# A change to a kernel

A Trainium2 kernel in Tile. Each change is traced through the code before it is run; then its result is given, and at the end why.

## The inputs

From the reference program:

~~~python
D_MODEL = 1024
BATCH = 1
SEQ = 256
DEPTH = 2
N_EVEN = (DEPTH + 1) // 2
N_ODD = DEPTH // 2
A_QK_DIM = 64
A_V_DIM = 2 * A_QK_DIM
A_WIDTH = D_MODEL // 2
A_HEADS = A_WIDTH // A_V_DIM
ROPE_DIM = A_QK_DIM // 4
ROPE_THETA = 500000.0
Q_BLOCK = 128
B_WIDTH = D_MODEL // 2
B_HEADS = 8
B_HEAD_DIM = B_WIDTH // B_HEADS
CONV_WIDTH = 4
LRU_C = 8.0
IN_WIDTH = 3 * A_WIDTH + 2 * B_WIDTH
POOL_WINDOWS = (2, 4, 8, 16)
POOL_GROUPS = len(POOL_WINDOWS)
POOL_GROUP_DIM = D_MODEL // POOL_GROUPS
FFN_DIM = 2816
N_EXPERTS = 8
TOP_K = 2
EXPERT_DIM = 3584
NORM_EPS = 1e-6
SUBLN_EPS = 1e-5
kernel_name = "hybrid_diffattn_rglru_pool_moe"
~~~

The reference program's inputs, by name, type and shape:

~~~text
x: float32 [1, 256, 1024]
ln_mix_even: float32 [1, 1024]
w_in_even: float32 [1, 1024, 2560]
lam_q1: float32 [1, 64]
lam_k1: float32 [1, 64]
lam_q2: float32 [1, 64]
lam_k2: float32 [1, 64]
subln_g: float32 [1, 128]
conv_w: float32 [1, 4, 512]
conv_b: float32 [1, 512]
rg_wa: float32 [1, 8, 64, 64]
rg_ba: float32 [1, 8, 64]
rg_wx: float32 [1, 8, 64, 64]
rg_bx: float32 [1, 8, 64]
rg_lam: float32 [1, 512]
w_out_even: float32 [1, 1024, 1024]
ln_ffn_even: float32 [1, 1024]
ffn_wg: float32 [1, 1024, 2816]
ffn_wu: float32 [1, 1024, 2816]
ffn_wd: float32 [1, 2816, 1024]
ln_mix_odd: float32 [1, 1024]
pool_w: float32 [1, 4, 256, 256]
pool_scale: float32 [1, 1024]
ln_ffn_odd: float32 [1, 1024]
router_w: float32 [1, 1024, 8]
moe_wg: float32 [1, 8, 1024, 3584]
moe_wu: float32 [1, 8, 1024, 3584]
moe_wd: float32 [1, 8, 3584, 1024]
final_g: float32 [1024]
~~~

## The kernel

This version passes the check below. Parts that the changes do not touch are left out, as marked.

~~~python
import math
from contextlib import ExitStack
import numpy as np
import concourse.bass as bass
import concourse.tile as tile
from concourse import mybir
from concourse._compat import with_exitstack
F32 = mybir.dt.float32
F32R = mybir.dt.float32r
BF16 = mybir.dt.bfloat16
I32 = mybir.dt.int32
AF = mybir.ActivationFunctionType
OP = mybir.AluOpType
AX = mybir.AxisListType
P = 128
S = 256
D = 1024
KD = D // P
NT = S // P
W = 2048
# ... lines 21 to 23 left out
E = 8
ED = 3584
C0, C1 = 64, 32
CAP = C0 + C1
EP = ED // 512
WINDOWS = (2, 4, 8, 16)
NEG = -1.0e30
RA, RB, HB = 5, 5, 5
# ... lines 32 to 36 left out
C_MASK, C_TRI, C_ONE, C_IOTA, C_ROPE, C_BAND = 0, 128, 256, 384, 512, 576
NB = 3 * 4 * P
C_END = C_BAND + NB
Q_LNE, Q_LNF, Q_LNO, Q_LNR, Q_SUB, Q_CW, Q_CB, Q_BA, Q_BX, Q_LAM = 0, 8, 16, 24, 32, 33, 49, 53, 57, 61
Q_ID = 65
# ... lines 42 to 45 left out
def hybrid_kernel(ctx, tc, x, cst, prm, row, gate, rtr, w_in, w_out, w_gu, w_dn, w_pool, m_gu, m_dn, out):
# ... lines 47 to 49 left out
    keep = ctx.enter_context(tc.tile_pool(name="keep", bufs=1))
    raws = ctx.enter_context(tc.tile_pool(name="raws", bufs=RA))
    halves = ctx.enter_context(tc.tile_pool(name="halves", bufs=HB))
    ps_ctx = ExitStack()
    ps = ps_ctx.enter_context(tc.tile_pool(name="ps", bufs=1, space=bass.MemoryType.PSUM))
    def bank(tag, name):
        return ps.tile([P, 512], F32, tag=tag, name=name, bufs={"acc": 4, "gu": 3, "tp": 1}[tag])
    h = keep.tile([P, NT, D], F32, name="h")
    cs = keep.tile([P, C_BAND], F32, name="cs")
# ... lines 59 to 61 left out
    ident = pr[:, Q_ID:Q_ID + P]
# ... lines 63 to 66 left out
    act.activation(warm, warm, AF.Copy)
    def keep_warm(n, src):
        b = bank("gu", "warm")
        for _ in range(n):
            pe.matmul(b[:, 0:src.shape[-1]], src[:, 0:P], src, start=True, stop=True)
# ... lines 72 to 74 left out
    for c in range(FC + 1):
        if c < FC:
            order += [("gu", w_gu[2 * c]), ("gu", w_gu[2 * c + 1])]
# ... lines 78 to 80 left out
    N = E * EP
    for n in range(N + 1):
        if n < N:
# ... lines 84 to 87 left out
    raw, split, at = {}, {}, {"load": 0, "piece": 0}
    slots = [(raws, None)] * RA
    class Two:
        def __init__(self):
            self.t = [halves.tile([P, W // 2], F32, tag=t_, name="two" + t_) for t_ in ("hi", "lo")]
        def tile(self, *a, **k):
            return self.t
# ... lines 95 to 97 left out
        def tile(self, *a, **k):
            return self.t
    def more_slots(new):
        slots[:0] = [(s_, None) for s_ in new]
    def load_to(n):
        while at["load"] < min(n, len(order)):
            i = at["load"]
            r = slots.pop(0)[0]
            if hasattr(r, "tile"):
                slots.append((r, i))
                r = r.tile([P, W], F32, tag="raw", name=f"raw{i}")
            cut = 2 if i < 2 or isinstance(r, list) else 4 if i == len(order) - 1 else 1
            for a in range(cut):
                if i == 0 and a:
                    sp.dma_start(h[:, :, 512:1024], x.rearrange("(t p) d -> p t d", p=P)[:, :, 512:1024])
                s_ = slice(a * W // cut, (a + 1) * W // cut)
                sp.dma_start(r[a] if isinstance(r, list) else r[:, s_], order[i][1][:, s_])
            raw[i] = r
            at["load"] += 1
    def load_free():
        while slots[0][1] is None or slots[0][1] in used or (slots[0][1], 1) in split:
# ... lines 119 to 123 left out
    def split_half(i, a, eng=None):
        if i >= MOE0 or (i, a) in split:
            return
        s_ = slice(a * W // 2, (a + 1) * W // 2)
        r = raw[i][:, s_]
        hi, lo = split[i, a] = [halves.tile([P, W // 2], F32R, tag=tag, name=f"{tag}{i}{a}") for tag in ("hi", "lo")]
        eng = eng or (pool if on_pool(i, a) else dve)
        act.activation(hi, r, AF.Copy)
        eng.tensor_tensor(lo, r, hi.bitcast(F32), op=OP.subtract)
    def blocks(i, width):
        n = W // 2 // width
        return lambda b: [lambda u=u: split[i, b // n][u][:, b % n * width:(b % n + 1) * width] for u in range(2)]
    def run_parts(parts, splits, jobs, eng):
        for q, mms in enumerate(parts):
# ... lines 138 to 143 left out
            for dst, l, r, start, stop in mms:
                l, r = (v_() if callable(v_) else v_ for v_ in (l, r))
                pe.matmul(dst, l, r, start=start, stop=stop)
    def run_piece(products, jobs=None, when=(0, 2), eng=None, parts=4):
# ... lines 148 to 151 left out
        n = len(mms) // parts
        load_free()
        lead = 2 * i + 4
        run_parts([mms[q * n:(q + 1) * n] for q in range(parts)], {q: [divmod(lead + a, 2)] for a, q in enumerate(when)},
# ... lines 156 to 164 left out
    def halve(dh, dl, src, scale=None):
        if scale is None:
            act.activation(dh, src, AF.Copy)
            dve.tensor_sub(dl, src, dh.bitcast(F32))
        else:
            act.activation(dh, src, AF.Copy, scale=scale)
            dve.scalar_tensor_tensor(dl, src, scale, dh.bitcast(F32), op0=OP.mult, op1=OP.subtract)
    nwt = keep.tile([P, 2, 8], F32, name="nwt")
    def rstd_steps(dst, v_):
        t_ = nwt[:, 1, 0:v_.shape[-1]]
        return [lambda: dve.tensor_scalar(dst.bitcast(I32), v_.bitcast(I32), -0.5, float(0x5F1FFFF9), op0=OP.mult, op1=OP.add),
                lambda: dve.scalar_tensor_tensor(t_, dst, -0.703952253, dst, op0=OP.mult, op1=OP.mult),
                lambda: dve.tensor_mul(t_, t_, v_),
                lambda: dve.scalar_tensor_tensor(dst, t_, 0.703952253 * 2.38924456, dst, op0=OP.add, op1=OP.mult),
                lambda: dve.scalar_tensor_tensor(t_, dst, HALLEY, dst, op0=OP.mult, op1=OP.mult),
                lambda: dve.tensor_mul(t_, t_, v_),
# ... lines 181 to 183 left out
    rs = keep.tile([P, NT], F32, name="rs")
    idb = keep.tile([P, P], BF16, name="idb")
    def squares(j, ts=range(NT), src=h):
        for t in ts:
            act.activation(junk, src[:, t, j * 512:(j + 1) * 512], AF.Square, scale=1.0 / 32, accum_out=ssq[:, t, j:j + 1])
    def rs_steps():
        v_ = nwt[:, 0, 0:NT]
        return [lambda: dve.scalar_tensor_tensor(v_, ssq[:, :, 0], 1e-6, ssq[:, :, 1], op0=OP.add, op1=OP.add)] + rstd_steps(rs, v_)
    def finish_rs():
        for step in rs_steps():
            step()
    def new_xt(name):
        return [keep.tile([P, KD, S], F32R, tag="x" + p, name=name + p, bufs=2) for p in "hl"]
    def transpose_pair(kk, tag="gu"):
        b = bank(tag, f"xt{kk}").rearrange("p (k s) -> p k s", k=2)
        for k2 in range(2):
            for t in range(NT):
                k = 2 * kk + k2
                pe.transpose(b[:, k2, t * P:(t + 1) * P], h[:, t, k * P:(k + 1) * P], ident)
        return b
    def halve_pair(kk, b, dst, gain, between=None, on_dve=False):
        ks = [(2 * kk + k2, b[:, k2, :]) for k2 in range(2)]
        for k, src in ks:
            if on_dve:
                dve.tensor_scalar(dst[0][:, k, :], src, gain[:, k:k + 1], None, op0=OP.mult)
            else:
                act.activation(dst[0][:, k, :], src, AF.Copy, scale=gain[:, k:k + 1])
        for k, src in ks:
            dve.scalar_tensor_tensor(dst[1][:, k, :], src, gain[:, k:k + 1], dst[0][:, k, :].bitcast(F32),
# ... lines 213 to 217 left out
    rsr = keep.tile([P, S], F32, tag="row", name="rsr")
    def rs_row_a(p):
        rows_["dg"] = p.tile([P, NT, P], F32, tag="dg", name="dg", bufs=1)
        for t in range(NT):
            dve.tensor_scalar(rows_["dg"][:, t, :], ident, rs[:, t:t + 1], None, op0=OP.mult)
    def rs_row_b():
        b = bank("tp", "rsr")
        for t in range(NT):
            pe.matmul(b[:, t * P:(t + 1) * P], cs[:, C_ONE:C_ONE + P], rows_["dg"][:, t, :], start=True, stop=True)
        act.activation(rsr, b[:, 0:S], AF.Copy)
    load_to(2)
    rows_ = {}
    with tc.tile_pool(name="mix", bufs=1) as mx:
        load_to(3)
        lq = mx.tile([P, 256], F32, name="lq")
        sp.dma_start(lq, row[:, R_LQ:R_END].to_broadcast([P, 256]))
        sp.dma_start(cs, cst[:, 0:C_BAND])
# ... lines 235 to 241 left out
        bs = [transpose_pair(kk) for kk in range(2)]
        for kk in range(2):
            halve_pair(kk, bs[kk], xt, lne, on_dve=kk == 1)
        split_half(0, 0)
        def rest_of_x():
            bs = [transpose_pair(kk) for kk in range(2, 4)]
            split_half(0, 1, dve)
            for kk in range(2):
                halve_pair(kk + 2, bs[kk], xt, lne)
            split_half(1, 0)
            squares(0)
            squares(1)
            split_half(1, 1)
            finish_rs()
            rs_row_a(mx)
        maskb = mx.tile([P, NT, 512], BF16, name="maskb")
        xb = mx.tile([P, 4, S + 4], F32, name="xb")
# ... lines 259 to 270 left out
        def prepare_more():
            act.activation(z, z, AF.Exp, scale=-1.0)
            dve.tensor_reduce(lv[:, 0:2], lq[:, 0:128].rearrange("p (a d) -> p a d", a=2), axis=AX.X, op=OP.add)
# ... lines 274 to 288 left out
        def prepare_c():
# ... lines 290 to 292 left out
            pool.tensor_copy(idb, ident)
            pool.memset(maskb[:, 1, :], 0.0)
            for i in range(4):
                pool.tensor_copy(maskb[:, 0, i * P:(i + 1) * P], cs[:, C_MASK:C_MASK + P])
                if i % 2:
                    pool.tensor_copy(maskb[:, 1, i * P:(i + 1) * P], cs[:, C_MASK:C_MASK + P])
        def channels(b):
            return P, lambda w: [(b[:, c, :], w(KD * c + k)[u], xt[t_][:, k, :], k == 0 and i == 0, k == KD - 1 and i == 2)
                                 for c in range(2) for i, (u, t_) in enumerate(PARTS) for k in range(KD)]
        def first_channels(bs):
            return P, lambda w: [(bs[c][:, 0:S], w(2 * k + c)[u], xt[t_][:, k, :], k == 0 and i == 0, k == KD - 1 and i == 2)
                                 for k4 in range(2) for i, (u, t_) in enumerate(PARTS) for c in range(2)
                                 for k in range(4 * k4, 4 * k4 + 4)]
        def tokens(bs, a):
            return 512, lambda w: [(bs[t], xt[t_][:, 4 * a + k, t * P:(t + 1) * P], w(k)[u], 4 * a + k == 0 and i == 0,
                                    4 * a + k == KD - 1 and i == 2)
# ... lines 309 to 311 left out
        cv = mx.tile([P, 4, S], F32, name="cv")
        qk = mx.tile([P, NT, 2, 512], F32, name="qk")
        v = mx.tile([P, NT, 512], F32, name="v")
        qkT = [mx.tile([P, H, S], F32, name=f"{n}T") for n in "qk"]
        def xb_out(ch, b):
            dve.tensor_tensor(xb[:, ch, 4:], b, rsr, op=OP.mult)
        def conv(ch):
            act.activation(cv[:, ch, :], xb[:, ch, 4:], AF.Identity, bias=pr[:, Q_CB + ch:Q_CB + ch + 1],
                           scale=pr[:, Q_CW + 12 + ch:Q_CW + 13 + ch])
            for j in range(3):
                i = Q_CW + j * 4 + ch
                dve.scalar_tensor_tensor(cv[:, ch, :], xb[:, ch, 1 + j:1 + j + S], pr[:, i:i + 1], cv[:, ch, :],
                                         op0=OP.mult, op1=OP.add)
        ri = mx.tile([P, 2, 4, S], F32, name="ri")
        gbank = {}
        def gates_a(g, cc):
            b = gbank[g, cc] = bank("gu", f"g{g}{cc}").rearrange("p (c s) -> p c s", c=2)
# ... lines 329 to 336 left out
        la = mx.tile([P, 4, S], F32, name="la")
        th = mx.tile([P, 4, S], F32, name="th")
        a2, rec = ri[:, 0], th
        fl = "p c s -> p (c s)"
        def lru_a():
            for ch in range(4):
                act.activation(la[:, ch, :], ri[:, 0, ch, :], AF.Exp, scale=nsp[:, ch:ch + 1])
                act.activation(th[:, ch, :], ri[:, 0, ch, :], AF.Tanh, scale=psp[:, ch:ch + 1])
# ... lines 345 to 354 left out
        def qk_out(bs, a, t):
            act.activation(qk[:, t, a, :], bs[t], AF.Copy, scale=rs[:, t:t + 1])
        def v_out(bs, t):
            act.activation(v[:, t, :], bs[t], AF.Copy, scale=rs[:, t:t + 1])
        def rope(t, a):
            r0 = C_ROPE + t * 32
            r_ = mx.tile([P, 2, 8, 16], F32, name="rt", bufs=2)
            q8 = qk[:, t, a, :].rearrange("p (g d) -> p g d", d=64)[:, :, 0:16]
            co = cs[:, r0:r0 + 16].rearrange("p (o c) -> p o c", o=1).to_broadcast([P, 8, 16])
            dve.tensor_tensor(r_[:, 0], q8, co, op=OP.mult)
            for half in range(2):
                sn = cs[:, r0 + 16 + 8 * half:r0 + 24 + 8 * half].rearrange("p (o c) -> p o c", o=1).to_broadcast([P, 8, 8])
# ... lines 367 to 369 left out
        def qkT_a(a, hp):
            b = qb[a, hp] = bank("gu", f"qkT{a}{hp}").rearrange("p (h s) -> p h s", h=2)
            for h2 in range(2):
                for t in range(NT):
                    hd = 2 * hp + h2
                    pe.transpose(b[:, h2, t * P:(t + 1) * P], qk[:, t, a, hd * P:(hd + 1) * P], ident)
# ... lines 376 to 382 left out
        def scores_a(g):
            t, h0, hs = GROUPS[g]
            nk = (t + 1) * P
            bb = sb[g] = [bank("gu" if g == 1 else "acc", f"sc{t}{h0}{m}") for m in range(2)]
# ... lines 387 to 392 left out
        def scores_b(g):
            t, h0, hs = GROUPS[g]
            for m in range(2):
                gs = slice(4 * m + h0, 4 * m + h0 + hs)
                dve.tensor_reduce(mxs[:, t, gs], sb[g][m].rearrange("p (h s) -> p h s", h=hs), axis=AX.X, op=OP.max)
# ... lines 398 to 400 left out
        def scores_c(g):
            t, h0, hs = GROUPS[g]
            nk = (t + 1) * P
            for i in range(hs):
                e = es[t, h0 + i] = mx.tile([P, 2, S], F32, name="ex", bufs=4)
                for m in range(2):
                    c = 4 * m + h0 + i
                    act.activation(e[:, m, 0:nk], sb[g][m][:, i * nk:(i + 1) * nk], AF.Exp, bias=nmx[:, t, c:c + 1],
                                   scale=0.125, accum_out=sums[:, t, c:c + 1])
# ... lines 410 to 422 left out
        def weights_a(g):
            t, h0, hs = GROUPS[g]
            b = wb[g] = bank("tp" if g == 1 else "gu", f"wT{g}")
            n = t + 1
            for i in range(hs):
                for kt in range(n):
                    pe.transpose(b[:, (i * n + kt) * P:(i * n + kt + 1) * P], es[t, h0 + i][:, 0, kt * P:(kt + 1) * P], ident)
# ... lines 430 to 433 left out
        def values_a(t):
            o = ob[t] = bank("gu", f"o{t}")
# ... lines 436 to 449 left out
        def values_d(t):
            m = nrm[:, 1, 4 * t:4 * t + 4].rearrange("p (h o) -> p h o", o=1).to_broadcast([P, H, P])
# ... lines 452 to 455 left out
        def outT_a(hp):
            b = qb[2, hp] = bank("gu", f"oT{hp}").rearrange("p (h s) -> p h s", h=2)
            for h2 in range(2):
                for t in range(NT):
                    hd = 2 * hp + h2
                    pe.transpose(b[:, h2, t * P:(t + 1) * P], qk[:, t, 0, hd * P:(hd + 1) * P], ident)
# ... lines 462 to 473 left out
        run_piece(first_channels(x0), {2: [rest_of_x]}, (6, 9), parts=12)
        run_piece(channels(x1), {2: [rs_row_b, F(xb_out, 0, x0[0][:, 0:S]), F(xb_out, 1, x0[1][:, 0:S])], 2.5: [prepare_a, F(conv, 0), F(conv, 1)]}, (2, 3))
# ... lines 476 to 495 left out
                                  0.5: [F(scores_c, 2), F(scores_d, 1), F(weights_b, 0, dve.tensor_copy)],
                                  1: [F(scores_d, 2)]})
        late_jobs[0] = {0: [F(weights_a, 1), F(v_out, bv, 0), F(v_out, bv, 1)], 1: [F(weights_b, 1, act.copy), F(weights_a, 2)],
                        2: [F(values_a, 0), F(weights_b, 2, act.copy)], 2.5: [F(gb_b, 2)],
                        3: [F(values_b, 0), F(values_a, 1)], 3.5: [F(gb_b, 3)]}
        late_jobs[1] = {0: [F(values_b, 1), values_c], 2: [F(values_d, 0), F(values_d, 1)],
                        3: [F(outT_a, 0), F(outT_a, 1), F(outT_b, 0), F(outT_b, 1)]}
        acc, het = {}, {}
        def out_products(pc):
            if pc == 0:
                for n in range(2):
                    for t in range(NT):
                        acc[t, n] = bank("acc", f"wo{t}{n}")
            k0 = (4, 6, 0, 2)[pc]
            return 512, lambda w: [(acc[t, n], mt[t_][:, k0 + k, t * P:(t + 1) * P], w(2 * n + k)[u],
                                    pc == 0 and k == 0 and i == 0, pc == 3 and k == 1 and i == 2)
                                   for n in range(2) for t in range(NT) for k in range(2) for i, (u, t_) in enumerate(PARTS)]
        for pc in range(2):
            run_piece(out_products(pc), late_jobs[pc])
    late = ctx.enter_context(tc.tile_pool(name="late", bufs=1))
    rawb = ctx.enter_context(tc.tile_pool(name="rawb", bufs=RB))
    work_ctx = ExitStack()
    work = work_ctx.enter_context(tc.tile_pool(name="work", bufs=2))
    xt = new_xt("xf")
    def add_half(n, t):
        hv = h[:, t, n * 512:(n + 1) * 512]
        dve.tensor_add(hv, hv, acc[t, n])
    def norm_pair(kk, gain, dst, between=()):
        halve_pair(kk, transpose_pair(kk), dst, gain, between)
    run_piece(out_products(2))
    lnf = pr[:, Q_LNF:Q_LNF + 8]
    run_piece(out_products(3), {2: [F(add_half, 0, 0), F(add_half, 0, 1)], 3: [F(norm_pair, 0, lnf, xt), F(norm_pair, 1, lnf, xt)]})
    rt_ = late.tile([P, 7, NT, E], F32, name="rt_")
    lg, rank, cmb, pos, off, tmp8, sgn = (rt_[:, i] for i in range(7))
    gt = late.tile([P, 3, NT], F32, name="gt")
    cnt = late.tile([P, E], F32, name="cnt")
# ... lines 532 to 538 stand in the diff
    lower = late.tile([P, NT, E, E], BF16, name="lower")
    rw = late.tile([P, KD, E], F32, name="rw")
    ba = late.tile([P, W], F32R, tag="band", name="ba").rearrange("p (b g s) -> p b g s", g=4, s=P)
    bah, bal = ba[:, 0:3], ba[:, 3]
    def load_late():
        sp.dma_start(rw, rtr)
        ps_ = late.tile([P, D], F32, tag="hl", name="ps_")
        sp.dma_start(ps_, row[:, R_PS:R_PS + D].to_broadcast([P, D]))
        rows_["ps"] = ps_.rearrange("p (a g c) -> p a g c", a=2, g=2)
        bn = late.tile([P, NB], F32, tag="hh", name="bn")
        sp.dma_start(bn, cst[:, C_BAND:C_END])
        rows_["band"] = bn.rearrange("p (b g s) -> p b g s", g=4, s=P)
    def bands():
        for i in range(3):
            pool.tensor_copy(bah[:, i], rows_["band"][:, i])
        pool.tensor_tensor(bal, rows_["band"][:, 0], bah[:, 0].bitcast(F32), op=OP.subtract)
        pool.tensor_copy(trib, cs[:, C_TRI:C_TRI + 2 * P].rearrange("p (a s) -> p a s", a=2))
        for k in range(KD):
            pool.tensor_scalar(rw[:, k, :], rw[:, k, :], pr[:, Q_LNR + k:Q_LNR + k + 1], None, op0=OP.mult)
        i8 = iota[:, 0:E]
        for t in range(NT):
            dve.tensor_tensor(lower[:, t], i8.rearrange("p (a b) -> p a b", a=1).to_broadcast([P, E, E]),
                              i8.rearrange("p (a b) -> p a b", b=1).to_broadcast([P, E, E]), op=OP.is_lt)
    def scale_pool(a):
        v_ = raw[MOE0 - 1][:, a * W // 2:(a + 1) * W // 2].rearrange("p (g k c) -> p g k c", g=2, k=2)
        for k in range(2):
            pool.tensor_tensor(v_[:, :, k, :], v_[:, :, k, :], rows_["ps"][:, a], op=OP.mult)
    def gate_up(bs, first):
        if first:
            return P, lambda w: [(bs[g], w(2 * k + g)[u], xt[t_][:, k, :], k == 0 and i == 0, k == KD - 1 and i == 2)
                                 for k4 in range(2) for g in range(2) for i, (u, t_) in enumerate(PARTS)
                                 for k in range(4 * k4, 4 * k4 + 4)]
        return P, lambda w: [(bs[g], w(KD * g + k)[u], xt[t_][:, k, :], k == 0 and i == 0, k == KD - 1 and i == 2)
                             for g in range(2) for i, (u, t_) in enumerate(PARTS) for k in range(KD)]
    def down(c):
        ht = het.pop(c)
# ... lines 575 to 581 left out
    def hidden(j, bs, eng=pool):
        c, k = divmod(j, 2)
        if k == 0:
            het[c] = [work.tile([P, 2, S], F32R, name=n, bufs=2) for n in ("heth", "hetl")]
        th_, tl_ = het[c]
        gu = work.tile([P, 2, S], F32, name="gu_", bufs=1)
        sg = work.tile([P, S], F32, name="sg", bufs=1)
        he = work.tile([P, S], F32, name="he", bufs=1)
        for g in range(2):
            dve.tensor_tensor(gu[:, g, :], bs[g], rsr, op=OP.mult)
        act.activation(sg, gu[:, 0, :], AF.Silu)
        eng.tensor_tensor(he, sg, gu[:, 1, :], op=OP.mult)
        act.activation(th_[:, k, :], he, AF.Copy)
# ... lines 595 to 598 left out
    first = [[bank("acc", f"gu{j}{g}")[:, 0:S] for g in range(2)] for j in range(2)]
    run_two([gate_up(bs, True) for bs in first],
            {0: [load_late], 1: [F(norm_pair, 2, lnf, xt), F(norm_pair, 3, lnf, xt)], 1.5: [F(squares, 0)], 2.5: [F(squares, 1)],
             3.5: [finish_rs, F(rs_row_a, work)]})
    for j in range(2, 2 * FC):
        b = bank("gu", f"gu{j}")
        bs = [b[:, g * S:(g + 1) * S] for g in range(2)]
# ... lines 606 to 615 left out
        run_piece(gate_up(bs, False), jobs)
        prev = bs
        if j == 2 * FC - 1:
            more_slots([Again(keep.tile([P, W], F32, tag="xl", name="spare", bufs=2))])
        if j % 2:
            run_piece(down(j // 2 - 1), {0: [F(hidden, j, bs, dve)]} if j == 2 * FC - 1 else None)
# ... lines 622 to 624 left out
    run_piece(down(FC - 1), {1.5: [F(add_half, 0, 0)], 2: [F(squares, 0, (0,))], 2.5: [F(add_half, 0, 1)],
                             3: [F(squares, 0, (1,)), F(add_half, 1, 0), F(squares, 1, (0,))]}, (0,), pool)
    tb = [transpose_pair(kk) for kk in range(2)]
# ... lines 628 to 631 left out
    squares(1, (1,))
# ... lines 633 to 636 left out
    work = ctx.enter_context(tc.tile_pool(name="experts", bufs=2))
    hh, hl = (late.tile([P, NT, D], F32R, tag=t_, name=t_) for t_ in ("hh", "hl"))
# ... lines 639 to 645 left out
                                    for i, (u, t_) in enumerate(PARTS[::2] + PARTS[1:2]) for k2 in range(2)]
    def mixed_out(t, n):
        ns = slice(n * 512, (n + 1) * 512)
        halve(hh[:, t, ns], hl[:, t, ns], pz[t, n], rs[:, t:t + 1])
    def band(t, n):
        b = pd[t, n] = bank("acc", f"pd{t}{n}")
        for g2 in range(2):
            g = 2 * n + g2
            gs = slice(g * 256, (g + 1) * 256)
            if t == 0:
                terms = ((bah[:, 0, g, :], hh[:, 0, gs]), (bah[:, 0, g, :], hl[:, 0, gs]), (bal[:, g, :], hh[:, 0, gs]))
            else:
                terms = ((bah[:, 1, g, :], hh[:, 0, gs]), (bah[:, 1, g, :], hl[:, 0, gs]),
                         (bah[:, 2, g, :], hh[:, 1, gs]), (bah[:, 2, g, :], hl[:, 1, gs]))
            for i, (l, r) in enumerate(terms):
                pe.matmul(b[:, g2 * 256:(g2 + 1) * 256], l, r, start=i == 0, stop=i == len(terms) - 1)
    def band_out(t, n):
        hv = h[:, t, n * 512:(n + 1) * 512]
        dve.tensor_add(hv, hv, pd[t, n])
    run_piece(pool_products, {0: [F(halve_pair, 3, tb[3], xp, lno)], 1.5: [F(mixed_out, 0, 0)],
                              2.5: [F(mixed_out, 1, 0)], 3.5: [F(mixed_out, 0, 1)]}, eng=pool)
    hT = keep.tile([P, KD, S], F32, tag="xh", name="hT", bufs=2)
    mixed_out(1, 1)
    def logits(b):
        for t in range(NT):
            for k in range(KD):
                pe.matmul(b[:, t * E:(t + 1) * E], hT[:, k, t * P:(t + 1) * P], rw[:, k, :], start=k == 0, stop=k == KD - 1)
    ones = cs[:, C_ONE:C_ONE + P].bitcast(BF16)
    for n in range(2):
        for t in range(NT):
            band(t, n)
    load_free()
    more_slots([Two() for _ in range(HB)])
    more_slots([Again(late.tile([P, W], F32, tag="hl", name="sparehl"))])
    more_slots([Again(keep.tile([P, W], F32, tag="x" + t_, name="spare" + t_, bufs=2)) for t_ in "lh"])
# ... lines 681 to 686 stand in the diff
        band_out(t, 1)
    dve.tensor_copy(hT[:, 2:4, :], tb[1])
# ... lines 689 to 700 stand in the diff
    dve.tensor_tensor(ahead[:, :, :, 1, :], other, own, op=OP.is_gt)
    dve.tensor_tensor(ahead[:, :, :, 0, :], ahead[:, :, :, 0, :], lower, op=OP.mult)
    dve.tensor_reduce(rank, ahead, axis=AX.XY, op=OP.add)
    dve.tensor_scalar(mskb, rank, 1.5, None, op0=OP.is_lt)
    pp_ = bank("acc", "pos")
    pe.matmul(pp_[:, 0:E], trib[:, 0, :], mskb[:, 0, :], start=True, stop=True)
    pe.matmul(pp_[:, E:2 * E], trib[:, 1, :], mskb[:, 0, :], start=True, stop=False)
    pe.matmul(pp_[:, E:2 * E], trib[:, 0, :], mskb[:, 1, :], start=False, stop=True)
    for t in range(NT):
# ... lines 710 to 716 stand in the diff
        dve.tensor_mul(tmp8, sgn, lg)
        dve.tensor_reduce(gt[:, 0], tmp8, axis=AX.X, op=OP.add)
# ... lines 719 to 731 stand in the diff
    ps2 = ctx.enter_context(tc.tile_pool(name="ps2", bufs=1, space=bass.MemoryType.PSUM))
    def bank2(tag, name, bufs=1):
        return ps2.tile([P, 512], F32, tag=tag, name=name, bufs=bufs)
# ... lines 735 to 759 stand in the diff
        for k in range(4):
            for t in range(NT):
                pe.matmul(v_[:, k], h[:, t, (4 * k4 + k) * P:(4 * k4 + k + 1) * P], s_[:, t, :], start=t == 0, stop=t == NT - 1)
        return v_
    def gather_c(x_, k4, b):
# ... lines 765 to 805 stand in the diff
        for i in range(3):
            pe.transpose(b[:, i * P:(i + 1) * P], sg[:, i, :], ident)
        het[n] = work.tile([P, 3, P], F32, name="het", bufs=2)
        act.copy(het[n].rearrange("p a c -> p (a c)"), b[:, 0:3 * P])
    def down_main(n, c):
        e, p = divmod(n, EP)
        if p == 0 and c == 0:
            y_[e] = bank2("y", "y")
        for r in range(2):
            for j in range(2):
                pe.matmul(y_[e][j * C0:(j + 1) * C0], het[n][:, r, c * C0:(c + 1) * C0], block(DOWN[n] + c, (2 * j + r) * 512),
# ... lines 817 to 844 stand in the diff
            ho[0] = late.tile([P, NT, D], F32, tag="hh", name="ho")
        for j in range(2):
            ns = slice(j * 512, (j + 1) * 512)
            dve.tensor_add(ho[0][:, t, ns], (h if first else ho[0])[:, t, ns], bs[j])
    MOE = [MOE0 + 6 * n - 2 * (n > 0) for n in range(N)]
# ... lines 850 to 856 stand in the diff
    fr = keep.tile([P, S], F32, tag="row", name="fr")
    fg = {}
    def final_gain(j):
        b = misc(f"fg{j}")
# ... lines 861 to 899 stand in the diff
    def finished(i):
        used.add(i)
# ... lines 902 to 919 stand in the diff
                results(n // EP - 1)
# ... lines 921 to 970 stand in the diff
            for i in range(4):
                w = whole(m_gu[(e * EP + p) * 4 + i])
                for kk in range(2):
                    for c in range(2):
                        k = 2 * i + kk
                        pe.matmul(bs[c], x_[:, k, :], w[:, (2 * kk + c) * 512:(2 * kk + c + 1) * 512], start=k == 0, stop=k == KD - 1)
            for c in range(2):
# ... lines 978 to 985 stand in the diff
                ht = work.tile([P, 3, P], F32, tag="het", name="hto", bufs=2)[:, 0:2]
                act.copy(ht, b[:, 0:2 * P].rearrange("p (a c) -> p a c", a=2))
                for j in range(2):
                    b = misc(f"yo{j}")
                    for k in range(2):
                        pe.matmul(b, ht[:, k, :], w[:, (2 * j + k) * 512:(2 * j + k + 1) * 512], start=k == 0, stop=k == 1)
                    dve.tensor_add(y[:, j], y[:, j], b)
        for t in range(NT):
            for j in range(2):
                b = misc(f"so{j}")
# ... lines 996 to 1006 stand in the diff
    i = np.arange(P)
    c[:, C_MASK:C_MASK + P] = np.where(i[None, :] <= i[:, None], 0.0, NEG)
    c[:, C_TRI:C_TRI + P] = i[:, None] < i[None, :]
    c[:, C_ONE:C_ONE + P] = 1.0
    c[:, C_IOTA:C_IOTA + P] = i[None, :]
    inv = np.float32(500000.0) ** (-np.arange(0, 16, 2, dtype=np.float32) / np.float32(16))
    for t in range(NT):
        ang = ((i + t * P).astype(np.float32)[:, None] * inv[None, :]).astype(np.float32)
        co, si = np.cos(ang), np.sin(ang)
        c[:, C_ROPE + 32 * t:C_ROPE + 32 * t + 32] = np.concatenate([co, co, -si, si], 1)
    src, dst = np.arange(S)[:, None], np.arange(S)[None, :]
    bands = [[], [], []]
    for w in WINDOWS:
        inside = (src <= dst) & (src > dst - w)
        a = inside / np.minimum(dst + 1, w) - (src == dst)
        for i, (r, q) in enumerate(((0, 0), (0, P), (P, P))):
            bands[i].append(a[r:r + P, q:q + P])
    c[:, C_BAND:C_END] = np.concatenate(sum(bands, []), 1)
    return c
def cols(a, n):
    return np.asarray(a).reshape(n, P).T
def rows(w, k):
    kt = w.shape[0] // P
    return w.reshape(kt // k, k, P, w.shape[1]).transpose(0, 2, 1, 3).reshape(kt // k, P, -1)
def wide_rows(w):
    return w.reshape(-1, 2, P, 2, 512).transpose(0, 2, 3, 1, 4).reshape(-1, P, W)
def channel_pairs(w):
    return w.reshape(KD, P, -1, 2, P).transpose(2, 1, 3, 0, 4).reshape(-1, P, W)
def by_row(w):
    return w.reshape(-1, P, 2, KD, P).transpose(0, 1, 3, 2, 4).reshape(-1, P, W)
def layout(i):
    g = {k: np.asarray(v) for k, v in i.items()}
    prm = np.concatenate([cols(g["ln_mix_even"], 8), cols(g["ln_ffn_even"], 8), cols(g["ln_mix_odd"], 8),
                          cols(g["ln_ffn_odd"], 8),
                          cols(g["subln_g"], 1), cols(g["conv_w"], 16), cols(g["conv_b"], 4), cols(g["rg_ba"], 4),
# ... lines 1042 to 1054 left out
    both = np.stack([g[n][0].reshape(E, 4, 2, P, EP, 2, 2, P) for n in ("moe_wg", "moe_wu")], 7)
    m_gu = both.transpose(0, 4, 1, 3, 2, 5, 6, 7, 8).reshape(-1, P, W)
    both = np.stack([g[n][0].reshape(KD, P, 2 * FC, P) for n in ("ffn_wg", "ffn_wu")], 0)
    w_gu = both.transpose(3, 2, 0, 1, 4).reshape(2 * FC, P, W)
    w_gu = np.concatenate([by_row(w_gu[:2]), w_gu[2:]], 0)
    w_dn = wide_rows(g["ffn_wd"][0])
    w_pool = g["pool_w"][0].reshape(4, 2, P, 256).transpose(2, 0, 1, 3).reshape(1, P, W)
    m_dn = wide_rows(g["moe_wd"][0].reshape(E * ED, D))
    rtr = g["router_w"][0].reshape(KD, P, E).transpose(1, 0, 2)
# ... lines 1064 to 1066 left out
def kernel(**inputs):
# ... lines 1068 to 1074 left out
    o = nc.dram_tensor("out_0", (S, D), F32, kind="ExternalOutput").ap()
# ... lines 1076 to 1078 left out
    return np.asarray(r.results[0]["out_0"]).reshape(1, S, D)
~~~

## The check

Each version is built for the chip and then run in the instruction-level simulator with its race detector on. The run must end, and the outputs must be finite and agree with the reference within bounds. A version can fail by a data race, a semaphore race, a deadlock, NaN or inf, wrong values, a read of memory that it has not written, or a refusal by the build. The simulator fills memory that was never written with NaN and refuses most reads of bytes that still belong to an earlier tile. Tile gives a tile its slot at its first write; tiles of one tag take their slots in the order in which the code first writes them, while other ready work may be reordered; a deadlock over slots is found when the kernel is built.

## Change 1, to the kernel above

~~~diff
--- before.py
+++ after.py
@@ -532,7 +532,6 @@
     most = late.tile([P, 1], I32, name="most")
     mskb = late.tile([P, NT, E], BF16, name="mskb")
     full = late.tile([P, E], I32, name="full")
-    sc2 = late.tile([P, NT, E, 2], F32, name="sc2")
     iota = cs[:, C_IOTA:C_IOTA + P]
     trib = late.tile([P, 2, P], BF16, name="trib")
     ahead = late.tile([P, NT, E, 2, E], BF16, name="ahead")
@@ -681,6 +680,7 @@
     load_free()
     for t in range(NT):
         band_out(t, 0)
+    squares(0)
     tb = [transpose_pair(kk) for kk in range(2)]
     act.copy(hT[:, 0:2, :], tb[0])
     for t in range(NT):
@@ -689,12 +689,13 @@
     tb = [transpose_pair(kk) for kk in range(2, 4)]
     act.copy(hT[:, 4:6, :], tb[0])
     dve.tensor_copy(hT[:, 6:8, :], tb[1])
+    squares(1)
+    finish_rs()
     lgb = bank("tp", "lg")
     logits(lgb)
     more_slots([Again(keep.tile([P, W], F32, tag="xh", name="spare3", bufs=2))])
     load_free()
     keep_warm(WARM[0], ones)
-    squares(0)
     dve.tensor_copy(lg, lgb[:, 0:NT * E].rearrange("p (t e) -> p t e", t=NT))
     other, own = (lg.rearrange("p t (a b) -> p t a b", **{n: 1}).to_broadcast([P, NT, E, E]) for n in "ab")
     dve.tensor_tensor(ahead[:, :, :, 0, :], other, own, op=OP.is_equal)
@@ -710,7 +711,6 @@
         pe.matmul(pp_[:, 2 * E:3 * E], trib[:, 1, :], mskb[:, t, :], start=t == 0, stop=t == NT - 1)
     keep_warm(WARM[1], ones)
     dve.tensor_scalar(off, mskb, 512.0, -512.0, op0=OP.mult, op1=OP.add)
-    squares(1)
     def slot_scalars_a():
         dve.tensor_scalar(sgn, rank, 0.0, 2.0, op0=OP.is_equal, op1=OP.mult)
         dve.tensor_sub(sgn, sgn, mskb)
@@ -719,13 +719,9 @@
         dve.tensor_mul(gt[:, 0], gt[:, 0], rs)
     def slot_scalars_b():
         act.activation(gt[:, 1], gt[:, 0], AF.Tanh, scale=0.5)
-        one8 = cs[:, C_ONE:C_ONE + E]
-        for t in range(NT):
-            dve.tensor_scalar(sc2[:, t, :, 0], one8, rs[:, t:t + 1], None, op0=OP.mult)
         for t in range(NT):
             dve.scalar_tensor_tensor(cmb[:, t, :], sgn[:, t, :], gt[:, 1, t:t + 1], mskb[:, t, :], op0=OP.mult, op1=OP.add)
-        for t in range(NT):
-            dve.tensor_scalar(sc2[:, t, :, 1], cmb[:, t, :], rs[:, t:t + 1], 0.5, op0=OP.mult, op1=OP.mult)
+        dve.tensor_scalar(cmb, cmb, 0.5, None, op0=OP.mult)
     dve.tensor_add(pos, off, pp_[:, 0:2 * E].rearrange("p (t e) -> p t e", t=NT))
     dve.tensor_copy(cnt, pp_[:, 2 * E:3 * E])
     ps_ctx.close()
@@ -735,25 +731,28 @@
     def misc(name):
         return bank2("misc", name, 2)
     lnr = pr[:, Q_LNR:Q_LNR + 8]
-    sel, xe, scl, het, y_ = {}, {}, {}, {}, {}
+    xe, het, y_ = {}, {}, {}
     yt = late.tile([P, W], F32, tag="band", name="yt")
     ysb, selT = yt[:, 0:1024].rearrange("p (a c) -> p a c", a=2), yt[:, 1024:1536].rearrange("p (a s) -> p a s", a=2)
+    selr = late.tile([P, NT, P], F32, name="selr")
+    selg = yt[:, 1536:2048].rearrange("p (t m s) -> p t m s", t=NT, m=2)
     go, yo = bank2("go", "go"), bank2("yo", "yo")
-    pool.memset(ysb, 0.0)
-    for b in (go, yo):
-        pe.matmul(b, ysb[:, 0, 0:P], ysb[:, 0], start=True, stop=True)
+    act.activation(go[:, 0:2 * P], iota.rearrange("p (o s) -> p o s", o=1).to_broadcast([P, 2, P]), AF.Copy, scale=0.0)
+    act.activation(yo, iota.rearrange("p (o s) -> p o s", o=1).to_broadcast([P, 4, P]), AF.Copy, scale=0.0)
     def counted():
-        dve.tensor_reduce(gt[:, 2, 0:1], cnt, axis=AX.X, op=OP.max)
-        dve.tensor_copy(most, gt[:, 2, 0:1])
+        dve.tensor_reduce(tmp8[:, 0, 0:1], cnt, axis=AX.X, op=OP.max)
+        dve.tensor_copy(most, tmp8[:, 0, 0:1])
+        dve.tensor_copy(gt[:, 2], rs)
         dve.tensor_scalar(full, cnt, C0 + 0.5, None, op0=OP.is_gt)
     def gather_a(e):
-        s_ = sel[e] = (yt[:, 1536:2048].rearrange("p (t m s) -> p t m s", t=NT, m=2) if e % 2 else
-                       late.tile([P, NT, 2, P], F32, tag="sel", name="sel"))
+        for t in range(NT):
+            dve.tensor_scalar(selr[:, t, 0:CAP], iota[:, 0:CAP], pos[:, t, e:e + 1], rs[:, t:t + 1], op0=OP.is_equal, op1=OP.mult)
+    def gates(e):
         for t in range(NT):
             for m, (a, c) in enumerate(((0, C0), (C0, C1))):
-                dve.tensor_scalar(s_[:, t, m].rearrange("p (o s) -> p o s", s=c),
+                dve.tensor_scalar(selg[:, t, m].rearrange("p (o s) -> p o s", s=c),
                                   iota[:, a:a + c].rearrange("p (o s) -> p o s", o=1).to_broadcast([P, P // c, c]),
-                                  pos[:, t, e:e + 1], None, op0=OP.is_equal)
+                                  pos[:, t, e:e + 1], cmb[:, t, e:e + 1], op0=OP.is_equal, op1=OP.mult)
     def gather_b(s_, k4):
         b, n = misc("xe"), s_.shape[-1]
         v_ = b[:, 0:4 * n].rearrange("p (k s) -> p k s", k=4)
@@ -765,41 +764,34 @@
         n = b.shape[-1]
         dve.tensor_tensor(x_[:, 4 * k4:4 * k4 + 4, :], b,
                           lnr[:, 4 * k4:4 * k4 + 4].rearrange("p (k o) -> p k o", o=1).to_broadcast([P, 4, n]), op=OP.mult)
-    def each_slot(s_):
-        return s_.rearrange("p t m s -> p t (m s)")[:, :, P - C0:P + C1]
-    def slot_scales(e):
-        b = misc("sl")
-        for m in range(2):
-            for t in range(NT):
-                pe.matmul(b[:, 2 * m:2 * m + 2], sel[e][:, t, m], sc2[:, t, e, :], start=t == 0, stop=t == NT - 1)
-        scl[e] = work.tile([P, 4], F32, name="scl", bufs=2)
-        dve.tensor_copy(scl[e], b[:, 0:4])
     gates_of = lambda b: b.rearrange("p (r g c) -> p r g c", g=2, c=P)
     def block(i, j, n=512):
         r = raw[i]
         return r[j // 1024][:, j % 1024:j % 1024 + n] if isinstance(r, list) else r[:, j:j + n]
-    def gate_up_main(n, b, i):
+    def gate_up_main(n, b, k):
         x_ = xe[n // EP % 2]
-        for kk in range(2):
-            for c in range(2):
-                k = 2 * i + kk
-                pe.matmul(b[c * C0:(c + 1) * C0], x_[:, k, 0:C0], block(MOE[n] + i, (2 * kk + c) * 512), start=k == 0, stop=k == KD - 1)
+        for c in range(2):
+            pe.matmul(b[c * C0:(c + 1) * C0], x_[:, k, 0:C0], block(MOE[n] + k // 2, (k % 2 * 2 + c) * 512), start=k == 0, stop=k == 1)
     big = {}
     def gate_up_more(n):
         x_ = xe[n // EP % 2]
-        with tc.If(big[n // EP] > 0, preferred_fallthrough_block=True):
-            for k in range(KD):
-                for c in range(2):
-                    for r in range(2):
-                        q = (2 * c + r) * C1
-                        pe.matmul(go[q:q + C1, 0:2 * P], x_[:, k, C0:CAP], block(MOE[n] + k // 2, (k % 2 * 2 + c) * 512 + r * 2 * P, 2 * P),
-                                  start=k == 0, stop=k == KD - 1)
+        for k in range(KD):
+            for c in range(2):
+                for r in range(2):
+                    q = (2 * c + r) * C1
+                    pe.matmul(go[q:q + C1, 0:2 * P], x_[:, k, C0:CAP], block(MOE[n] + k // 2, (k % 2 * 2 + c) * 512 + r * 2 * P, 2 * P),
+                              start=k == 0, stop=k == KD - 1)
+    def more(parts):
+        for e in sorted({n // EP for _, n in parts}):
+            with tc.If(big[e] > 0, preferred_fallthrough_block=True):
+                for f, n in parts:
+                    if n // EP == e:
+                        f(n)
     def hidden_a(n, b):
-        s4 = scl[n // EP]
         sg = work.tile([P, 3, P], F32, name="sg", bufs=2)
-        for v_, g_, a in ((sg[:, 0:2], gates_of(b), 0), (sg[:, 2:3], gates_of(go[:, 0:2 * P]), 2)):
-            act.activation(v_, g_[:, :, 0, :], AF.Silu, scale=s4[:, a:a + 1])
-            dve.scalar_tensor_tensor(v_, v_, s4[:, a + 1:a + 2], g_[:, :, 1, :], op0=OP.mult, op1=OP.mult)
+        for v_, g_ in ((sg[:, 0:2], gates_of(b)), (sg[:, 2:3], gates_of(go[:, 0:2 * P]))):
+            act.activation(v_, g_[:, :, 0, :], AF.Silu)
+            dve.tensor_tensor(v_, v_, g_[:, :, 1, :], op=OP.mult)
         return sg
     def hidden_b(n, sg):
         b = bank2("tp", "tp")
@@ -817,28 +809,27 @@
                           start=p == c == r == 0, stop=p == EP - 1 and c == r == 1)
     def down_more(n):
         e, p = divmod(n, EP)
-        with tc.If(big[e] > 0, preferred_fallthrough_block=True):
-            for r in range(2):
-                for j in range(2):
-                    for c in range(2):
-                        q = (2 * j + c) * C1
-                        pe.matmul(yo[q:q + C1], het[n][:, 2, (2 * c + r) * C1:(2 * c + r + 1) * C1], block(DOWN[n] + c, (2 * j + r) * 512),
-                                  start=p == r == 0, stop=p == EP - 1 and r == 1)
+        for r in range(2):
+            for j in range(2):
+                for c in range(2):
+                    q = (2 * j + c) * C1
+                    pe.matmul(yo[q:q + C1], het[n][:, 2, (2 * c + r) * C1:(2 * c + r + 1) * C1], block(DOWN[n] + c, (2 * j + r) * 512),
+                              start=p == r == 0, stop=p == EP - 1 and r == 1)
     def results(e):
+        dve.tensor_copy(ysb[:, 1], yo)
         act.copy(ysb[:, 0], y_[e])
-        dve.tensor_copy(ysb[:, 1], yo)
-    def scatter_a(s_):
+    def scatter_a():
         b = misc("st")
         for t in range(NT):
             for m in range(2):
-                pe.transpose(b[:, m * S + t * P:m * S + (t + 1) * P], s_[:, t, m], ident)
+                pe.transpose(b[:, m * S + t * P:m * S + (t + 1) * P], selg[:, t, m], ident)
         dve.tensor_copy(selT.rearrange("p a s -> p (a s)"), b)
     ho = {}
-    def scatter_b(t, n=2):
-        bs = [misc(f"sc{t}{j}") for j in range(2)]
-        for m in range(n):
+    def scatter_b(t, room=lambda name: misc(name)):
+        bs = [room(f"sc{t}{j}") for j in range(2)]
+        for m in (1, 0):
             for j in range(2):
-                pe.matmul(bs[j], selT[j * C0:(j + 1) * C0, m, t * P:(t + 1) * P], ysb[j * C0:(j + 1) * C0, m], start=m == 0, stop=m == n - 1)
+                pe.matmul(bs[j], selT[j * C0:(j + 1) * C0, m, t * P:(t + 1) * P], ysb[j * C0:(j + 1) * C0, m], start=m == 1, stop=m == 0)
         return bs
     def scatter_c(t, bs, first=False):
         if not ho:
@@ -850,7 +841,6 @@
     DOWN = [MOE0 + 6 * n + 8 - 4 * (n == N - 1) for n in range(N)]
     at["piece"] = MOE0
     gather_a(0)
-    finish_rs()
     def load_big(e):
         big[e] = pe.value_load(full[0:1, e:e + 1], min_val=0, max_val=1)
     xe = [work.tile([P, KD, CAP], F32, name=f"xe{i}", bufs=1) for i in range(2)]
@@ -861,39 +851,44 @@
         for i in range(2):
             pe.matmul(b[:, i * S:(i + 1) * S], ident[0:4, 2 * j + i:2 * j + i + 1].to_broadcast([4, P]), fr[0:4], start=True, stop=True)
         act.copy(fg[0][:, j * 512:(j + 1) * 512], b)
-    bs = [gather_b(each_slot(sel[0]), k4) for k4 in range(2)]
+    bs = [gather_b(selr[:, :, 0:CAP], k4) for k4 in range(2)]
     for k4 in range(2):
         gather_c(xe[0], k4, bs[k4])
     jobs, gb_, sc_ = {}, {}, {}
     def do(n, q, f, *a):
         jobs.setdefault((n, q), []).append(F(f, *a))
     def gather_next(e, k4):
-        gb_[k4] = gather_b(each_slot(sel[e]), k4)
+        gb_[k4] = gather_b(selr[:, :, 0:CAP], k4)
     def gathered(e, k4):
         gather_c(xe[e % 2], k4, gb_[k4])
     def scatter_next(t):
         sc_[t] = scatter_b(t)
     def scattered(e, t):
         scatter_c(t, sc_[t], e == 0)
+    def late_gains():
+        fg[0] = raws.tile([P, W], F32, tag="raw", name="fg")
+        for j in range(2):
+            final_gain(j)
     do(0, 2, slot_scalars_a)
     do(0, 2, slot_scalars_b)
     do(0, 2, counted)
-    do(0, 3, slot_scales, 0)
     do(0, 4, load_big, 0)
-    for e in range(1, E):
+    for e in range(E):
         n = e * EP
-        do(n - 4, 2, gather_a, e)
-        do(n - 3, 1, gather_next, e, 0)
-        do(n - 3, 3, gathered, e, 0)
-        do(n - 2, 1, gather_next, e, 1)
-        do(n - 2, 3, gathered, e, 1)
-        do(n - 1, 1, slot_scales, e)
-        do(n, 1, load_big, e)
-        do(n + 1, 0, lambda e=e: scatter_a(sel[e - 1]))
-        do(n + 1, 2, scatter_next, 0)
-        do(n + 1, 4, scattered, e - 1, 0)
-        do(n + 2, 1, scatter_next, 1)
-        do(n + 2, 3, scattered, e - 1, 1)
+        if e:
+            do(n - 4, 2, gather_a, e)
+            do(n - 3, 1, gather_next, e, 0)
+            do(n - 3, 3, gathered, e, 0)
+            do(n - 2, 1, gather_next, e, 1)
+            do(n - 2, 3, gathered, e, 1)
+            do(n, 1, load_big, e)
+            do(n + 1, 1, scatter_next, 0)
+            do(n + 1, 3, scattered, e - 1, 0)
+            do(n + 2, 1, scatter_next, 1)
+            do(n + 2, 3, scattered, e - 1, 1)
+        do(n + 3, 0, gates, e)
+        do(n + 4, 1, scatter_a)
+    do(N - 1, 1, late_gains)
     def due(n, q):
         for f in jobs.get((n, q), ()):
             f()
@@ -902,18 +897,20 @@
         load_free()
     for n in range(N):
         b = bank2("gu", f"mg{n}", 2)
-        for i in range(4):
-            due(n, i)
-            gate_up_main(n, b, i)
+        for k in range(KD):
+            if k % 2 == 0:
+                due(n, k // 2)
+            if k != 1:
+                gate_up_main(n, b, k)
         due(n, 4)
-        gate_up_more(n)
+        more([(gate_up_more, n)] + [(down_more, n - 1)] * (n > 0))
+        gate_up_main(n, b, 1)
         for i in range(4):
             finished(MOE[n] + i)
         sg = hidden_a(n, b)
         if n:
             for c in range(2):
                 down_main(n - 1, c)
-            down_more(n - 1)
             for c in range(2):
                 finished(DOWN[n - 1] + c)
             if n % EP == 0:
@@ -921,50 +918,43 @@
         hidden_b(n, sg)
         if n == EP:
             sp.dma_start(fr[0:4], row[:, R_FG:R_FG + D].rearrange("o (j c) -> (o j) c", j=4))
+    more([(down_more, N - 1)])
     for c in range(2):
         down_main(N - 1, c)
-    down_more(N - 1)
     def norm_out():
         o = raws.tile([P, W], F32, tag="raw", name="out").rearrange("p (t d) -> p t d", t=NT)
-        fg[0] = raws.tile([P, W], F32, tag="raw", name="fg")
         js = [slice(j * 512, (j + 1) * 512) for j in range(2)]
-        for j in range(2):
-            final_gain(j)
-        for j in range(2):
-            squares(j, src=ho[0])
+        for t in range(NT):
+            for j in range(2):
+                squares(j, (t,), src=ho[0])
         finish_rs()
         for t in range(NT):
             for j in range(2):
                 dve.scalar_tensor_tensor(o[:, t, js[j]], ho[0][:, t, js[j]], rs[:, t:t + 1], fg[0][:, js[j]], op0=OP.mult, op1=OP.mult)
                 sp.dma_start(out[t * P:(t + 1) * P, js[j]], o[:, t, js[j]])
     results(E - 1)
-    scatter_a(sel[E - 1])
+    bs = [scatter_b(0), scatter_b(1, lambda name: bank2("gu", name, 2))]
     for t in range(NT):
-        scatter_c(t, scatter_b(t))
+        scatter_c(t, bs[t])
     norm_out()
     def whole(src):
         r = raws.tile([P, W], F32, tag="raw", name="over")
         sp.dma_start(r, src)
         return r
     def rest_of(e, r):
-        s_ = late.tile([P, NT, 2, P], F32, tag="sel", name="sel2").rearrange("p t m s -> p m t s")[:, 0]
-        s2 = work.tile([P, NT, 2], F32, name="s2", bufs=1)
+        s_ = selr
         x_ = rawb.tile([P, W], F32, tag="raw", name="x_")[:, 0:D].rearrange("p (k s) -> p k s", k=KD)
         y = rawb.tile([P, W], F32, tag="raw", name="y")[:, 0:D].rearrange("p (j c) -> p j c", j=2)
         dve.memset(y, 0.0)
         for t in range(NT):
             dve.tensor_scalar(s_[:, t, :], iota, pos[:, t, bass.ds(e, 1)], -float(CAP + r * P), op0=OP.subtract, op1=OP.is_equal)
-            dve.tensor_copy(s2[:, t, :], sc2[:, t, bass.ds(e, 1), :])
+            dve.tensor_scalar(selg[:, t, 0], s_[:, t, :], cmb[:, t, bass.ds(e, 1)], None, op0=OP.mult)
+            dve.tensor_scalar(s_[:, t, :], s_[:, t, :], rs1[:, t:t + 1], None, op0=OP.mult)
         for k4 in range(2):
             gather_c(x_, k4, gather_b(s_, k4))
-        b = misc("so")
-        for t in range(NT):
-            pe.matmul(b[:, 0:2], s_[:, t, :], s2[:, t, :], start=t == 0, stop=t == NT - 1)
-        s4 = work.tile([P, 4], F32, tag="scl", name="s4", bufs=2)
-        dve.tensor_copy(s4[:, 0:2], b[:, 0:2])
         b = misc("to")
         for t in range(NT):
-            pe.transpose(b[:, t * P:(t + 1) * P], s_[:, t, :], ident)
+            pe.transpose(b[:, t * P:(t + 1) * P], selg[:, t, 0], ident)
         dve.tensor_copy(selT[:, 0], b[:, 0:S])
         with tc.For_i(0, EP, 1) as p:
             bs = [bank2("gu", f"go{c}", 2) for c in range(2)]
@@ -978,8 +968,8 @@
                 w = whole(m_dn[(e * EP + p) * 2 + c])
                 sg = work.tile([P, 3, P], F32, tag="sg", name="sgo", bufs=2)[:, 0:2]
                 g_ = gates_of(bs[c])
-                act.activation(sg, g_[:, :, 0, :], AF.Silu, scale=s4[:, 0:1])
-                dve.scalar_tensor_tensor(sg, sg, s4[:, 1:2], g_[:, :, 1, :], op0=OP.mult, op1=OP.mult)
+                act.activation(sg, g_[:, :, 0, :], AF.Silu)
+                dve.tensor_tensor(sg, sg, g_[:, :, 1, :], op=OP.mult)
                 b = bank2("tp", "tpo")
                 for i in range(2):
                     pe.transpose(b[:, i * P:(i + 1) * P], sg[:, i, :], ident)
@@ -996,11 +986,13 @@
                 pe.matmul(b, selT[:, 0, t * P:(t + 1) * P], y[:, j], start=True, stop=True)
                 hv = ho[0][:, t, j * 512:(j + 1) * 512]
                 dve.tensor_add(hv, hv, b)
+    rs1 = gt[:, 2]
     many = nc.values_load(most[0:1, 0:1], min_val=0, max_val=S)
     with tc.If(many > CAP):
         with tc.For_i(0, E, 1) as e_:
             for r in range(2):
                 rest_of(e_, r)
+        late_gains()
         norm_out()
 def constants():
     c = np.zeros((P, C_END), np.float32)
~~~

### Trace

**Step 1. Hunks in order.**
- `sc2` (128 B) leaves `late`.
- `squares(0)`, `squares(1)` and `finish_rs()` move ahead of the logits. They touch `h`, `junk`, `ssq`, `nwt`, `rs`.
- `slot_scalars_b` halves `cmb` in place and no longer builds `sc2`.
- `selr` is a new 1024 B tile. `selg` is `yt[:, 1536:2048]`. ACT initialises `go` and `yo` instead of memset plus matmul. `counted` uses `tmp8` and saves `rs` in `gt[:, 2]`. `gather_a` is split from `gates`.
- `slot_scales` goes. `gate_up_main` takes one `k`. `more` merges the conditional blocks, and `hidden_a` loses its scales.
- `results` swaps its copies. `scatter_a` reads `selg`. `scatter_b` runs m as 1, 0 and takes `room`.
- The job table changes, and `late_gains` takes a `raws` slot at (N-1, 1).
- The main loop order and the tail change. `rest_of` uses `selr`, `selg` and `rs1`.

**Step 2. Early `rs`.** Does `squares` read a finished `h`? `band_out(t, 0)` for both t precedes `squares(0)`, and `band_out(t, 1)` precedes `squares(1)`. The older `rs` was last needed by `mixed_out(1, 1)`, earlier in the code, so the write-after-read is tracked. `gather_a(0)` now reads `rs`, and `finish_rs()` stands well above it.

**Step 3. Arithmetic.** Before, gate and up were scaled by `rs` through `scl`, and up also by `cmb*0.5`. Now `selr` holds one-hot times `rs`, so both products carry `rs`. `selg` holds one-hot times `cmb`, already halved, and is applied after the down product. Down is linear, so the results agree. The halving runs once, at (0, 2), and `gates(0)` comes at (3, 0). Unselected tokens have `pos` near -512 and match no slot.

**Step 4. Slot layout.** For m=0, 64 slots are repeated twice; for m=1, 32 slots four times. `yo` rows `q=(2j+c)*32` hold partial sums over c. Rows `j*64:(j+1)*64` of `selT[:, 1]` carry the same selection in both halves, so K=64 adds both. With m=1 `start=m == 1` is first and `stop=m == 0` last. `bs[0]` and `bs[1]` are separate banks, so the two row tiles do not share one.

**Step 5. Lifetimes of `selr`, `selg`, `selT`, `ysb`.** EP=7.
- `selr`: expert 0 is gathered before the loop. Expert 1 is written at (3, 2) and read at (4, 1) and (5, 1). Expert 7 is written at (45, 2) and read at (46, 1) and (47, 1). One tile is enough.
- `selg`/`selT`: expert 0 at (3, 0) and (4, 1), read at (8, 1) and (9, 1). Expert 1 overwrites at (10, 0) and (11, 1). Expert 7 comes at (52, 0) and (53, 1), and the tail reads it after n=55.
- `ysb`: `results(0)` runs at n=7, the readers are at 8 and 9, and the next write is at 14.
- `yt` is no longer memset; its halves are written by `results`, `scatter_a` and `gates` before each read. Tag "band" needs the old `ba` released, whose last readers are the `band` matmuls above.

**Step 6. `go` and `yo`.** Is anything read unwritten? `hidden_a` reads `go[:, 0:2 * P]`, exactly what ACT writes; `results` reads all 512 columns of `yo`, also written. iota times 0.0 is finite zero. ACT does not change `has_written`, as the Trainium skill's "PSUM — Partial Sum Buffer" states. Each conditional group opens with `start=k == 0` or `start=p == r == 0` in its own 32-partition quadrant. Stale values for a small expert are finite and meet zero columns of `selT`. The fp32 PSUM write is legal for ACT. The output is `[P, 256]` and the input `[P, 2, P]`, likewise `[P, 512]` and `[P, 4, P]`; element counts agree. Whether the builder demands equal shapes is not visible, and the Trainium skill does not say; this stays a residual risk.

**Step 7. `gate_up_main`.** Order is k=0, 2, 3, 4, 5, 6, 7, then the conditional block, then 1. Start falls on 0, stop on 1, and eight terms are summed. The two c outputs start at partitions 0 and 64, different quadrants. `go` and `yo` are other banks, so their starts do not clear this group. `block(MOE[n] + 0, 1024)` for k=1 is read before `finished(MOE[n] + i)`.

**Step 8. `more`.** At n=0 it has one part, and `big[0]` comes from `due(0, 4)`. At n=7, `down_more(6)` sits under `big[0]` and `gate_up_more(7)` under `big[1]`, loaded at (7, 1). `results(0)` follows. At n=8, `down_more(7)` starts `yo` anew after that copy. `het[n-1]` was written by `hidden_b(n-1)`. Are the `DOWN[n-1]` blocks in `raw` before `finished(MOE[n] + i)`? They are MOE0+6n+2 and +3, while MOE[n] begins at MOE0+6n-2, a span of six. RA, RB and HB alone give 15 slots, so they are loaded. The last call, `down_more(55)`, precedes `results(7)`.

**Step 9. `fg` in `raws` at (55, 1).** Could it deadlock? Blocks still to be read are 328 to 335 past MOE0, eight of them, all loaded given at least 15 slots. If `raws` were full of these, the ACT copy into `fg` would wait for PE reads. Five of these blocks include at least three of 328 to 333, whose PE reads (`gate_up_main(55)` and `down_main(54)`, with their `more` parts) need only ACT work written before that copy, not the two "misc" banks `final_gain` holds. No cycle forms. `fr` was loaded at n=7.

**Step 10. PSUM tags.** gu 2, misc 2, tp 1, y 1, go 1, yo 1 make eight. `gather_next` holds one misc between q=1 and q=3, beside "st" at (n+4, 1). `scatter_next` holds two and releases them at q=3. In the tail `scatter_b(1)` takes both gu slots, whose last reader `hidden_a(55)` is past.

**Step 11. Overflow branch.** `norm_out` overwrites `rs`, yet `rest_of` reads `rs1 = gt[:, 2]`, saved in `counted` at (0, 2); slices 0 and 1 do not overlap it. `tmp8` is idle after `slot_scalars_a`. `selg[:, t, 0]` is formed from the plain one-hot before `s_` is multiplied by `rs1`. `late_gains()` rebuilds `fg` before the second `norm_out`. The dynamic scalar `cmb[:, t, bass.ds(e, 1)]` has the form of `pos`. SBUF use falls: 2048 B of "sel" and 128 B of `sc2` go, and 1024 B arrives.

**Step 12. Weighing.** No line traced gives a race, an unwritten read or a changed result. The riskiest new access is the ACT initialisation of `go` and `yo`, closed for values by `start=k == 0` and `start=p == r == 0`; only shape strictness at build remains open. The forecast is that the version will pass.

Verdict before the run: it passes the check (chance of passing: 82 in 100).

### Result

The version passed the check.

## Why change 1 passed

A near version deadlocked:

~~~text
DeadlockException: Deadlock detected!
Tile over_8875 (needed by I-8816, BassTileLoopBlock from kernel.py::992) is waiting for a slot of tag 'raw' of pool 'raws' (bufs=5); only 1 of that tag's slots is held (by fg_8661), but this control-flow block can't start until as many are free as its body uses.
If the tiles on a line above must be live at the same time, raise bufs= for their tag or give some of them another tag.
  line 1067, in kernel: with tile.TileContext(nc) as tc:
~~~

From that version to this one:

~~~diff
--- before.py
+++ after.py
@@ -922,8 +922,8 @@
     for c in range(2):
         down_main(N - 1, c)
-    def norm_out(ts=range(NT)):
+    def norm_out():
         o = raws.tile([P, W], F32, tag="raw", name="out").rearrange("p (t d) -> p t d", t=NT)
         js = [slice(j * 512, (j + 1) * 512) for j in range(2)]
-        for t in ts:
+        for t in range(NT):
             for j in range(2):
                 squares(j, (t,), src=ho[0])
@@ -993,4 +993,5 @@
             for r in range(2):
                 rest_of(e_, r)
+        late_gains()
         norm_out()
 def constants():
~~~

The easiest place to break is `fg`. `late_gains` now takes it from tag `raw` of pool `raws` at `do(N - 1, 1, late_gains)`, and the first `norm_out` reads it. The overflow branch then runs loops in `rest_of`. One trip of `tc.For_i(0, EP, 1)` calls `whole` four times for `m_gu` and twice for `m_dn`, so six `over` tiles pass through that tag's five slots.

The second `norm_out` reads `fg[0]` after those loops. In the near version, which has no `late_gains()` before it, that read is of the first `fg`, so the tile stays live across the loop. Its message says so: `over_8875` waits, only one slot is held, "by fg_8661", and a control-flow block cannot start "until as many are free as its body uses". That rule comes from the message; five needed against four free follows from the code.

Here `late_gains()` stands after the loops and before the second `norm_out`. It binds `fg[0]` to a new tile and refills it, so the first tile's last reader is the first `norm_out` and all five slots can come free. The refill still has its source: `fr` lives in `keep`, and the printed lines write it only at `n == EP`.

The trace in hindsight. The forecast was right, but the reasons only partly reach the cause. Step 11 names the deciding line, "`late_gains()` rebuilds `fg` before the second `norm_out`", yet treats it as data preparation, not as what frees a `raws` slot. Step 9 asks about deadlock only at (55, 1), and no step counts the six `whole` calls per trip against `bufs=5`. Its recounted numbers hold: blocks 328 to 335, eight in all. Steps 8 and 9 lean on left-out lines for how the `rawb` slots join the load queue. The pass settles step 6's doubt about shape strictness at build for the ACT writes to `go` and `yo`, and step 9's slot question. Chip behaviour was not run.

To carry over. When a tile in a rotating pool is filled earlier and read on both sides of a control-flow block but not inside it, count the slots of that tag the block's body uses; if that many do not stay free beside the tile, see that it is released before the block or made anew after it, or raise `bufs=` or give it another tag.
